# A change to a kernel

A Trainium2 kernel in Tile. Each change is traced through the code before it is run; then its result is given, and at the end why.

## The inputs

From the reference program:

~~~python
D_MODEL = 1024
BATCH = 1
SEQ = 512
DEPTH = 2
GRID_W = 64
CTX_LEN = 256
N_MIXERS = 3
DN_ALPHA = (2 * DEPTH) ** 0.25
DN_BETA = (8 * DEPTH) ** -0.25
LN_EPS = 1e-5
RK_HEAD = 64
RK_HEADS = D_MODEL // RK_HEAD
RK_DECAY_LORA = 64
RK_ICLR_LORA = 64
RK_GATE_LORA = 128
RK_DECAY_SCALE = math.exp(-0.5)
RK_GN_EPS = 64e-5
POOL_WINDOWS = (2, 4, 8, 16)
POOL_GROUP = D_MODEL // len(POOL_WINDOWS)
GDN_HEAD = 128
GDN_HEADS = D_MODEL // GDN_HEAD
GDN_CONV = 4
GDN_CHUNK = 64
GDN_NORM_EPS = 1e-6
GDN_IN = 4 * D_MODEL + 4 * GDN_HEADS
D_FF = 2816
N_EXPERTS = 8
TOP_K = 2
D_FF_EXPERT = 1408
N_RWKV_LAYERS = len(range(0, DEPTH, N_MIXERS))
N_POOL_LAYERS = len(range(1, DEPTH, N_MIXERS))
N_GDN_LAYERS = len(range(2, DEPTH, N_MIXERS))
N_DENSE_LAYERS = len(range(0, DEPTH, 2))
N_MOE_LAYERS = len(range(1, DEPTH, 2))
DEPTH_2 = 1
GLA_HEADS = 4
GLA_VAL_WIDTH = D_MODEL // 2
GLA_DV = GLA_VAL_WIDTH // GLA_HEADS
GLA_DK = GLA_DV // 2
GLA_KEY_WIDTH = GLA_HEADS * GLA_DK
def setup_inputs(seed=0):
    out = dict(first_inputs(seed))
    for name, value in second_inputs(seed + 1).items():
        if name != "x":
            out[name + "_2"] = value
    return out
def setup_inputs(seed=0):
    import zlib
    import numpy as np
    out = dict(_drawn_inputs(seed))
    spreads = {}
    factors = {'ctx': 2.813,
     'c_ctx': 2.87,
     'rk_lnx_b': 4.004,
     'moe_router_b': 3.148,
     'gla_norm_w_2': 9.849,
     'router_group_b_2': 12.626,
     'router_expert_b_2': 13.763,
     'final_norm_w_2': 8.029,
     'rk_k_k': 3.644,
     'norm2_w_2': 3.794}
    for name, (base, spread) in spreads.items():
        noise = np.random.default_rng([zlib.crc32(name.encode()), seed]).standard_normal(out[name].shape)
        drawn = base * np.exp(spread * noise) if base else spread * noise
        out[name] = jnp.asarray(drawn.astype(out[name].dtype))
    for name, factor in factors.items():
        out[name] = (out[name] * factor).astype(out[name].dtype)
    return out
~~~

## The kernel

This version passes the check below. Parts that the changes do not touch are left out, as marked.

~~~python
import itertools
import math
from contextlib import ExitStack
import numpy as np
import concourse.bass as bass
import concourse.tile as tile
from concourse import mybir
F32 = mybir.dt.float32
F32R = mybir.dt.float32r
I32 = mybir.dt.int32
AF = mybir.ActivationFunctionType
OP = mybir.AluOpType
# ... lines 13 to 15 left out
D = 1024
KB = 8
T = 512
NT = 4
TC = 256
TA = T + TC
DN_ALPHA = 4.0 ** 0.25
# ... lines 23 to 25 left out
class K:
# ... lines 27 to 44 left out
    def weights(self, ctx, bufs=3, side=None):
        self.wp = ctx.enter_context(self.tc.tile_pool(reuse_waits="tile", name="wraw", bufs=bufs, side=side))
    def wload(self, src, shape, queue=None):
        w = self.wp.tile(shape, F32, name="wraw")
        (queue or self.nc.sync).dma_start(out=w, in_=src)
        return w
    def split(self, raw, shape, pool=None, name="w", bufs=None, step=None, eng=None, later=False):
        return self.split_into([pool.tile(shape, F32R, name=name + n, bufs=bufs) for n in ("hi", "lo")], raw, step, eng,
                               later)
    def split_into(self, parts, raw, step=None, eng=None, later=False):
        nc = self.nc
        hi, lo = parts
        n = raw.shape[1]
        step = step or n
        for i in range(0, n, step):
            c = slice(i, i + step)
            t = nc.scalar.activation(hi[:, c], raw[:, c], AF.Copy)
            if later:
                self.tc.keep_in_program_order(t)
            (eng or nc.vector).tensor_tensor(out=lo[:, c], in0=raw[:, c], in1=hi[:, c].bitcast(F32), op=OP.subtract)
        return hi, lo
    def mm3(self, ps, l, r, start, stop, later=False):
        nc = self.nc
        t = nc.tensor.matmul(ps, lhsT=l[0], rhs=r[0], start=start, stop=False)
        if later:
            self.tc.keep_in_program_order(t)
        nc.tensor.matmul(ps, lhsT=l[0], rhs=r[1], start=False, stop=False)
        nc.tensor.matmul(ps, lhsT=l[1], rhs=r[0], start=False, stop=stop)
    def rstd(self, var, n, eps):
# ... lines 74 to 76 left out
        nc.scalar.activation(s, var, AF.Sqrt, scale=1.0 / n, bias=self.eps[eps])
# ... lines 78 to 81 left out
        t = self.sm.tile(shape, F32, name="rs_t")
        if shape[1:] == [1]:
            nc.vector.tensor_scalar(out=t, in0=r, scalar1=r, scalar2=v, op0=OP.mult, op1=OP.mult)
        else:
            nc.vector.tensor_tensor(out=t, in0=r, in1=r, op=OP.mult)
            nc.vector.tensor_tensor(out=t, in0=t, in1=v, op=OP.mult)
# ... lines 88 to 95 stand in the diff
FB = DFF // 128
class Affine:
    def __init__(self, k, cols, g, b):
        self.k, self.cols, self.src = k, cols, (g, b)
    def fold(self, pool, sc, sh=None):
        nc = self.k.nc
        g, b = self.cols
        sc2 = pool.tile([128, KB], F32, name="fsc")
        nc.vector.tensor_tensor(out=sc2, in0=g, in1=sc, op=OP.mult)
        if sh is None:
            return sc2
        sh2 = pool.tile([128, KB], F32, name="fsh")
# ... lines 108 to 116 stand in the diff
                if later:
                    k.tc.keep_in_program_order(t)
    def apply(self, x, out=None, eng=None, later=False):
        out, eng = x if out is None else out, eng or self.k.nc.vector
        t = eng.tensor_tensor(out=out, in0=x, in1=self.rows[0], op=OP.mult)
        if later:
            self.k.tc.keep_in_program_order(t)
        eng.tensor_tensor(out=out, in0=out, in1=self.rows[1], op=OP.add)
    def after(self, room, x, s):
        m, r = moments(self.k, room, x, s)
# ... lines 127 to 134 left out
def moments(k, room, x, s):
# ... lines 136 to 140 left out
    nc.scalar.activation(room(), x, AF.Square, bias=m, accum_out=v)
    return m, k.rstd(v, D, LN_EPS)
def normalise(k, room, x, s):
    m, r = moments(k, room, x, s)
    k.nc.vector.tensor_scalar(out=x, in0=x, scalar1=m, scalar2=r, op0=OP.add, op1=OP.mult)
def rms_out(k, x, w, out):
    nc = k.nc
    for xi, t in zip(x, out):
# ... lines 149 to 152 left out
def to_cm(k, pp, pool, x, scale, bias):
    nc = k.nc
    hi, lo = (pool.tile([128, KB, T], F32R, name="h" + n) for n in ("hi", "lo"))
    for tb in (2, 3, 1, 0):
        tok = slice(tb * 128, tb * 128 + 128)
        for kb in range(0, KB, 4):
# ... lines 159 to 162 left out
            for j in range(4):
                nc.scalar.activation(t[:, j], ps[:, j], AF.Identity, scale=scale[:, kb + j:kb + j + 1],
                                     bias=bias[:, kb + j:kb + j + 1])
            nc.vector.tensor_copy(out=hi[:, kb:kb + 4, tok], in_=t)
            nc.vector.tensor_tensor(out=lo[:, kb:kb + 4, tok], in0=t, in1=hi[:, kb:kb + 4, tok].bitcast(F32),
                                    op=OP.subtract)
    return hi, lo
def ffn(k, z, left, x, aff, sc, sh, gt, w1, w3, w2, aside, then):
    nc, tc = k.nc, k.tc
    with ExitStack() as ctx:
        hpool = ctx.enter_context(tc.tile_pool(reuse_waits="tile", name="ffn_h", bufs=1, side="right"))
        sc, sh = aff.fold(hpool, sc, sh)
        with tc.tile_pool(reuse_waits="tile", name="ffn_tp", bufs=2, space=PSUM) as pp:
            h = to_cm(k, pp, hpool, z, sc, sh)
        for tb in (2, 3, 1, 0):
            nc.scalar.activation(x[tb], z[tb], AF.Copy)
        left.close()
        wp = ctx.enter_context(tc.tile_pool(reuse_waits="tile", name="ffn_w", bufs=2))
# ... lines 181 to 184 left out
        steps = (None for a in aside for _ in a(lambda: pool.tile([128, D], F32, name="row", bufs=2),
                                                lambda: pa.tile([128, 512], F32, name="aside")))
        hid = {}
        def up(fb):
            ps = []
            for w in (w1, w3):
                src = w[:, fb * 128:(fb + 1) * 128].rearrange("(kb p) f -> p kb f", p=128)
                raw = k.wload(src, [128, KB, 128])
                s = k.split(raw, [128, KB, 128], pool=wp)
# ... lines 194 to 196 left out
                ps.append(p)
# ... lines 198 to 200 left out
            hi = pool.tile([128, T], F32R, name="hid", bufs=15)
            lo = pool.tile([128, T], F32R, name="hil", bufs=15)
# ... lines 203 to 205 left out
        def down(g, half, tbs, meanwhile):
            ps = {tb: po.tile([128, 512], F32, name="down") for tb in tbs}
            for f0 in range(0, GF, 2):
                n = min(2, GF - f0)
                src = w2[(g * GF + f0) * 128:(g * GF + f0 + n) * 128, half * 512:half * 512 + 512].rearrange(
# ... lines 211 to 215 left out
                for f, tb in order:
                    tok = slice(tb * 128, tb * 128 + 128)
                    hi, lo = hid[g * GF + f0 + f]
# ... lines 219 to 222 left out
        GF = FB // NG
# ... lines 224 to 238 left out
        for _ in steps:
            pass
        steps = iter(())
        then.begin(pool, lambda: [pool.tile([128, T], F32R, name=n, bufs=15) for n in ("hid", "hil")],
# ... lines 243 to 255 left out
        for _ in steps:
# ... lines 257 to 280 left out
def top2(k, pool, keep, l):
# ... lines 282 to 304 left out
    ex = pool.tile([128, NT], F32, name="t2_ex")
# ... lines 306 to 312 left out
class Lists:
    def __init__(self, k, pool, keep, masks, E, tag, hot_tile, blocks=4, rows=128):
# ... lines 315 to 323 left out
        self.dst, self.src = (keep.tile([128, 4, E], I32, name=n) for n in ("d_dst", "d_src"))
        self.sf = [keep.tile([128, NT], F32, name=f"d_sf{i}") for i in range(2)]
        with tc.tile_pool(reuse_waits="tile", name=tag + "dps", bufs=1, space=PSUM) as pp:
# ... lines 327 to 340 left out
        self.slot = pool.tile([128, n * 128], F32, name="slot")
        self.k.nc.gpsimd.iota(self.slot, pattern=[[1, n * 128]], base=0, channel_multiplier=0,
                              allow_small_or_imprecise_dtypes=True)
    def make(self, pool, pp, hot_tile, b0, b1, rows=128):
        k, nc, E, n = self.k, self.k.nc, self.E, b1 - b0
        w = (n - 1) * 128 + rows
        pd = [pp.tile([128, n, E], F32, name=f"d_pd{i}") for i in range(2)]
        for i in range(2):
            hot = hot_tile([128, NT, w])
            for tb in range(NT):
                nc.vector.tensor_scalar(out=hot[:, tb], in0=self.slot[:, b0 * 128:b0 * 128 + w],
# ... lines 352 to 358 left out
        nc.scalar.activation(f, pd[0][:rows], AF.Copy, bias=2.0 * T)
        nc.vector.tensor_tensor(out=f, in0=f, in1=pd[1][:rows], op=OP.add)
        nc.vector.tensor_scalar(out=t, in0=f, scalar1=float(T), scalar2=-float(T), op0=OP.is_ge, op1=OP.mult)
        nc.vector.tensor_tensor(out=self.src[:rows, b0:b1], in0=f, in1=t, op=OP.add)
        nc.vector.tensor_copy(out=self.dst[:rows, b0:b1], in_=f)
    def others(self, b0):
        tc = self.k.tc
        with tc.tile_pool(reuse_waits="tile", name="d_o", bufs=2) as pool, \
                tc.tile_pool(reuse_waits="tile", name="d_op", bufs=1, space=PSUM) as pp:
            self.slots(pool, 4)
            self.make(pool, pp, lambda sh: pool.tile(sh, F32R, name="hot"), b0, 4)
# ... lines 370 to 374 left out
def gather_rows(k, out, rows, idx):
    return k.nc.gpsimd.indirect_dma_start(out=out, out_offset=None, in_=rows,
                                          in_offset=bass.IndirectOffsetOnAxis(ap=idx, axis=0))
# ... lines 378 to 380 left out
def experts(k, ctx, tag, E, NF, xrows, yrows, dst, src, cnt, w1, w3, w2, variants, most, least=0, sums=None):
    nc, tc = k.nc, k.tc
    NFB = NF // 128
    S = 64
    n = -(-NFB // 3)
    widths = [128 * (NFB // n + (i < NFB % n)) for i in range(n)]
    WD = max(widths)
    FH = -(-NFB // 2)
    ahead = sums is not None
    spare = sums and list(sums.x)
    pg = ctx.enter_context(tc.tile_pool(reuse_waits="tile", name=tag + "g", bufs=2, space=PSUM))
    wp = ctx.enter_context(tc.tile_pool(reuse_waits="tile", name=tag + "w", bufs=3))
    hp = ctx.enter_context(tc.tile_pool(reuse_waits="tile", name=tag + "h", bufs=2))
    two = hp.tile([128, S], F32, name="two", bufs=1)
    nc.vector.tensor_tensor(out=two, in0=k.ident[:, 0:S], in1=k.ident[:, S:2 * S], op=OP.add)
    turn = [0, 0]
    def load(src, shape):
        i = turn[0]
        turn[0] += 1
        if i % 5 < 2:
            raw = hp.tile(shape, F32, name=f"raw{turn[1]}", bufs=2)
            nc.sync.dma_start(out=raw, in_=src)
            return raw
        return k.wload(src, shape)
    def parts(src, shape):
        i = turn[0]
        raw = load(src, shape)
        name, bufs = (f"w{turn[1]}", 1) if i % 4 == 0 else ("w", None)
        out = [wp.tile(shape, F32R, name=name + q, bufs=bufs) for q in ("hi", "lo")]
        return k.split_into(out, raw, 1 if i == 0 else None)
    def room(i):
        return hp.tile([128, KB, 256], F32, name=f"xf{i}", bufs=1)
    def places(i):
        r = spare[0:2] if spare else two_rows()
        return r, room(i), spare[2:4] if spare else r, sums and hp.tile([128, 2], F32, name=f"share{i}", bufs=1)
    def two_rows():
        r = room(1).rearrange("p (a b) t -> p a (b t)", a=2)
        return [r[:, i] for i in range(2)]
    def fetch(e, b0, rx):
# ... lines 420 to 426 stand in the diff
            tok = slice(i * 128, i * 128 + 128)
            for q in range(2):
                ps = pg.tile([128, 4, 128], F32, name="tp")
                for j in range(4):
                    kb = q * 4 + j
                    t = nc.tensor.transpose(ps[:, j], r[:, kb * 128:(kb + 1) * 128], k.ident)
                    if later and j == 0:
                        tc.keep_in_program_order(t)
                if sums is None:
                    nc.scalar.activation(rx[1][:, q * 4:q * 4 + 4, tok], ps, AF.Copy)
                else:
                    for j in range(4):
                        kb = q * 4 + j
                        nc.scalar.activation(rx[1][:, kb, tok], ps[:, j], AF.Identity, scale=sums.cols[0][:, kb:kb + 1],
                                             bias=sums.cols[1][:, kb:kb + 1])
# ... lines 442 to 454 left out
    def row_out(out, ps, c, share, on_act):
        if sums:
            r = ps.shape[0]
            nc.vector.scalar_tensor_tensor(out=out, in0=ps, scalar=share[0:r], in1=sums.gt[0:r, c], op0=OP.mult,
                                           op1=OP.mult)
        elif on_act:
            nc.scalar.activation(out, ps, AF.Copy)
        else:
            nc.vector.tensor_copy(out=out, in_=ps)
    class Rows:
        def __init__(self, e, b0, tiles):
            self.e, self.b0, self.tiles = e, b0, tiles
        def __call__(self, i, c):
            return self.tiles[i][:, c]
        def done(self, q, c, sizes):
            if q == 3:
                for i, r in enumerate(sizes):
                    at = (slice(0, r), self.b0 + i, slice(self.e, self.e + 1))
                    if sums:
                        scatter_rows(k, yrows, self.tiles[i][0:r], sums.at[at], compute_op=OP.add)
                    else:
                        scatter_rows(k, yrows, self.tiles[i][0:r], dst[at])
    class LastRows:
        def __init__(self):
            self.now, self.left = {}, None
        def __call__(self, i, c):
            name, bufs = ("silu", 3) if i else (f"gu{c.start // 256 % 2}", 1)
            self.now[i] = hp.tile([128, WD], F32, name=name, bufs=bufs)[:, :256]
            return self.now[i]
        def done(self, q, c, sizes):
            ys = [self.now[i][0:r] for i, r in enumerate(sizes)]
            if self.left:
                self.left()
            self.left = lambda: sums.take(q, c, ys, lambda: pg.tile([128, 2, 256], F32, name="up", bufs=4))
            if q == 3:
                self.left()
    def results(e, b0, rx):
        return LastRows() if sums and e == E - 1 and b0 == 0 else Rows(e, b0, rx[2])
    def whole_weights(e, b0, N, rx, nxt):
        xf = rx[1]
        hid = hp.tile([128, NFB, N], F32, name="hs")
        c0 = 0
        for ci, n in enumerate(widths):
            f0, nf = c0 // 128, n // 128
            ps = []
            for w in (w1, w3):
                ws = w_in(w, e, c0, n, load)
# ... lines 502 to 506 left out
                ps.append(p)
# ... lines 508 to 547 left out
    def body(e, b0, units, rx, nxt):
# ... lines 549 to 554 left out
        for i, half in pieces:
# ... lines 556 to 559 left out
            hs.append(hp.tile([128, NFB, S] if units == 1 else [128, NFB, 2, n], F32 if units == 1 else F32R, name="hs"))
        c0 = 0
        for ci, n in enumerate(widths):
            acts = []
            for i, w in enumerate((w1, w3)):
                ws = w_in(w, e, c0, n, parts)
                for (b, half), x, h in zip(pieces, xs, hs):
# ... lines 567 to 570 left out
                    if half:
# ... lines 572 to 577 left out
                        pt = [pg.tile([128, nf, S], F32, name="tp") for _ in range(2)]
                        for q, t in enumerate((acts.pop(0), g)):
# ... lines 580 to 584 left out
                        else:
                            a = hp.tile([128, WD // 128, S], F32, name="silu", bufs=3)[:, :nf]
# ... lines 587 to 590 left out
                    else:
                        if i == 0:
                            s = hp.tile([128, WD], F32, name="silu", bufs=3)[:, :n]
                            nc.scalar.activation(s, ps, AF.Silu)
                            acts.append(s)
                            continue
                        s = acts.pop(0)
# ... lines 598 to 601 left out
                    nc.scalar.activation(h[:, f0:f0 + nf, 0], a, AF.Copy)
                    nc.vector.tensor_tensor(out=h[:, f0:f0 + nf, 1], in0=a, in1=h[:, f0:f0 + nf, 0].bitcast(F32),
                                            op=OP.subtract)
# ... lines 605 to 607 left out
        ys = results(e, b0, rx)
        if units == 1:
            narrow_out(e, hs[0], ys, sums and rx[3][:, 0:1])
            return
        for q in range(4):
            c = slice(q * 256, q * 256 + 256)
            ws = w_out(e, c, parts)
            for (b, half), h in zip(pieces, hs):
                y = ys(b, c)
                share = sums and rx[3][:, b:b + 1]
# ... lines 618 to 620 left out
                if half:
                    t = hp.tile([S, 256], F32, name="yl", bufs=1)
                    nc.scalar.activation(t, ps[S:2 * S], AF.Copy)
                    nc.vector.tensor_tensor(out=t, in0=ps[0:S], in1=t, op=OP.add)
                    row_out(y[0:S], t, c, share, True)
                else:
                    row_out(y, ps, c, share, q < 3)
# ... lines 628 to 631 left out
    def choose(e, rv, b0, vs, rx, rn):
        if len(vs) == 1:
            if rn:
                fetch(e + 1, 0, rn)
            elif ahead and not b0:
                if vs[0] == 4:
                    rest(e, rv, lambda: now(e, 2))
                sums.begin(room(0))
            body(e, b0, vs[0], rx, lambda: prep(rn, True) if rn else None)
            if rn and vs[0] == 4:
                fetch(e, 2, rx)
                prep(rx)
                rest(e, rv, lambda: rx)
            return
        m = (len(vs) - 1) // 2
        with tc.If(rv < b0 * 128 + int(vs[m] * S) + 1) as c:
            choose(e, rv, b0, vs[:m + 1], rx, rn)
        with c.Else():
            choose(e, rv, b0, vs[m + 1:], rx, rn)
    def now(e, b0):
        rx = places(0)
        fetch(e, b0, rx)
        prep(rx)
        return rx
    def rest(e, rv, rx):
# ... lines 657 to 663 stand in the diff
            rx = rn
        return
    for b0 in (0, 2):
        with tc.If(most > 128 * b0):
            for e in range(E):
                rv = count(e)
                with tc.If(rv > (128 * b0 or least)):
                    choose(e, rv, b0, variants, now(e, b0), None)
class Experts64:
    PARTS, RAWS = 3, 3
    def __init__(self, k, ctx, tag, E, w1, w3, w2):
        self.k, self.E, self.w2 = k, E, w2
        tc = k.tc
        self.todo = [w[e].rearrange("(p kb) f -> p (kb f)", p=128)[:, j * 2048:(j + 1) * 2048]
                     for e in range(E) for w in (w1, w3) for j in range(2)]
        self.rp = ctx.enter_context(tc.tile_pool(reuse_waits="tile", name=tag + "r", bufs=1))
        self.wp = ctx.enter_context(tc.tile_pool(reuse_waits="tile", name=tag + "w", bufs=self.PARTS))
        self.hp = ctx.enter_context(tc.tile_pool(reuse_waits="tile", name=tag + "h", bufs=2))
        self.raw, self.parts, self.w2raw, self.n = [], [], {}, 0
        for _ in range(3 + self.RAWS):
            self.load()
        self.load2(0)
    def place(self):
        self.n += 1
        if self.n % (3 + self.RAWS) < 3:
            return self.k.wp.tile([128, 2048], F32, name="wraw")
        return self.rp.tile([128, 2048], F32, name="raw", bufs=self.RAWS)
    def load(self):
        if self.todo:
            raw = self.place()
            self.k.nc.sync.dma_start(out=raw, in_=self.todo.pop(0))
            self.raw.append(raw.rearrange("p (a b) -> p a b", a=4))
    def load2(self, e):
        self.w2raw[e] = []
        for h in range(2):
            raw = self.place() if e == self.E - 1 else self.hp.tile([128, 2 * D], F32, name="w2raw", bufs=3)
            self.k.nc.sync.dma_start(out=raw, in_=self.w2[e].rearrange("(p fb) n -> p (fb n)", p=128)[
                :, h * 2 * D:(h + 1) * 2 * D])
            self.w2raw[e].append(raw.rearrange("p (a n) -> p a n", a=2))
# ... lines 703 to 708 stand in the diff
        return self.parts.pop(0)
    def run(self, ctx, tag, x, p, xrows, yrows, share, dst, src):
        k, hp, E = self.k, self.hp, self.E
        nc, tc = k.nc, k.tc
        NF, S = 512, 64
        NFB = NF // 128
        pg = ctx.enter_context(tc.tile_pool(reuse_waits="tile", name=tag + "g", bufs=1, space=PSUM))
        two = hp.tile([128, S], F32, name="two", bufs=1)
        nc.vector.tensor_tensor(out=two, in0=k.ident[:, 0:S], in1=k.ident[:, S:2 * S], op=OP.add)
        dst2, src2 = (hp.tile([128, E // 2], I32, name=n, bufs=1) for n in ("dst2", "src2"))
        for j in range(2):
            nc.vector.tensor_copy(out=src2[j * S:j * S + S], in_=src[0:S, 0, j:E:2])
        for j in range(2):
            nc.vector.tensor_copy(out=dst2[j * S:j * S + S], in_=dst[0:S, 0, j:E:2])
        R, X, GU, HID, Y = {}, {}, {}, {}, {}
        def fetch(q):
            R[q] = hp.tile([128, D], F32, name="xr")
            gather_rows(k, R[q], xrows, src2[:, q:q + 1])
        def prep(q):
            r = R.pop(q).rearrange("t (p kb) -> t kb p", kb=KB)
            ps = pg.tile([128, KB, 2, S], F32, name="tp")
            for kb in range(KB):
                nc.tensor.transpose(ps[:, kb].rearrange("p a s -> p (a s)"), r[:, kb], k.ident)
            x = hp.tile([128, KB, 2, 2, S], F32R, name="xx")
            for j in range(2):
                nc.scalar.activation(x[:, :, j, 0], ps[:, :, j], AF.Copy)
                nc.vector.tensor_tensor(out=x[:, :, j, 1], in0=ps[:, :, j], in1=x[:, :, j, 0].bitcast(F32),
                                        op=OP.subtract)
            X[q] = x
        def up(e, i):
# ... lines 739 to 748 left out
            g = hp.tile([128, NF], F32, name=f"gu{i}", bufs=1)
            if i == 0:
                nc.scalar.activation(g, ps, AF.Copy)
# ... lines 752 to 754 left out
        def turn(e):
            ps = pg.tile([128, 2, NFB, S], F32, name="tu")
            for i in range(2):
                g = GU.pop((e, i)).rearrange("t (p f) -> t f p", f=NFB)
                for f in range(NFB):
                    nc.tensor.matmul(ps[:, i, f], lhsT=g[:, f], rhs=two, start=True, stop=True)
            h = hp.tile([128, NFB, S], F32, name="hid")
# ... lines 762 to 764 left out
        def down(e):
            h, raws = HID.pop(e), self.w2raw.pop(e)
            j = e % 2
            if j == 0:
                Y[e // 2] = hp.tile([128, D], F32, name="ye")
# ... lines 770 to 775 left out
            nc.scalar.activation(y[:, 0:512], ps[0:S], AF.Copy)
            nc.vector.tensor_copy(out=y[:, 512:], in_=ps[S:2 * S])
            if j and e < E - 1:
                scatter_rows(k, yrows, Y.pop(e // 2), dst2[:, e // 2:e // 2 + 1])
# ... lines 780 to 794 left out
        for e in range(E):
# ... lines 796 to 808 left out
            if e == E - 2:
                assert not self.todo
                self.load2(E - 1)
            if e % 2 and e + 1 < E:
                prep(e // 2 + 1)
# ... lines 814 to 817 left out
        tc.keep_in_program_order(nc.scalar.activation(root, k.part, AF.Sqrt))
        for tb in range(NT):
            others(tb, rows[tb])
        down(E - 1)
        y = Y.pop(q)
        names = itertools.cycle(("yo", "up0", "yo", "up1"))
        for tb in range(NT):
# ... lines 825 to 830 left out
def rows_of(k, pool, yrows, tb):
    out = []
    for i in range(2):
        r = pool.tile([128, D], F32, name="yrow", bufs=8)
        k.nc.sync.dma_start(out=r, in_=yrows[i * T + tb * 128:i * T + tb * 128 + 128])
        out.append(r)
    return out
def token_rows(k, dram, tag):
    rows = dram.tile([T + 1, D], F32, name=tag + "xrows")
    k.nc.scalar.dma_start(out=rows[T:].rearrange("o (p c) -> (o p) c", p=128), in_=k.zero)
    return rows
def logits(k, rp, pp, x, rw, rb, E, rs):
    nc = k.nc
    lg = rp.tile([128, NT, E], F32, name="lg")
    for tb in range(NT):
        r = rs(tb)
        pl = pp.tile([128, E], F32, name="pl")
        for kb in range(0, KB, 4):
# ... lines 849 to 852 left out
            nc.scalar.activation(t, ps, AF.Copy)
            for j in range(4):
                nc.tensor.matmul(pl, lhsT=t[:, j], rhs=rw[:, kb + j], start=kb + j == 0, stop=kb + j == KB - 1)
        nc.vector.scalar_tensor_tensor(out=lg[:, tb], in0=pl, scalar=r, in1=rb, op0=OP.mult, op1=OP.add)
    return lg
# ... lines 858 to 867 left out
class Moe1:
    E = 8
    def __init__(self, k, ctx, x, aff, ln, sc, sh, gt, router_w, router_b, w1, w3, w2):
        self.k, self.ctx, self.x, self.aff, self.ln, self.sc, self.sh, self.gt = k, ctx, x, aff, ln, sc, sh, gt
        self.rw, self.rb, self.w = router_w, router_b, (w1, w3, w2)
        self.keep = ctx.enter_context(k.tc.tile_pool(reuse_waits="tile", name="moe1", bufs=1, side="right"))
        self.dram = ctx.enter_context(k.tc.tile_pool(reuse_waits="tile", name="moe1d", bufs=1, space=DRAM))
        self.xrows = token_rows(k, self.dram, "m1")
    def prepare(self, pool, wparts, parts, tp, yp):
# ... lines 877 to 879 left out
        self.xres = dram.tile([T + 128, D], F32, name="xres")
        nc.scalar.dma_start(out=self.xres[T:], in_=self.xrows[T:].to_broadcast([128, D]))
        self.share = share_table(k, dram)
        keep = self.keep
        self.cols = self.aff.fold(keep, self.sc(), self.sh())
        rw = pool.tile([128, KB, E], F32, name="rw")
# ... lines 886 to 892 stand in the diff
        nc = k.nc
        tbs = (two, two + 1)
        for tb in tbs:
            nc.sync.dma_start(out=self.xrows[tb * 128:(tb + 1) * 128], in_=x[tb])
        pl = [self.yp()[:, :E] for _ in tbs]
        for kb in range(0, KB, 2):
            ps = self.tp()
            for j in range(2):
                for i, tb in enumerate(tbs):
                    nc.tensor.transpose(ps[:, j * 256 + i * 128:j * 256 + i * 128 + 128],
                                        x[tb][:, (kb + j) * 128:(kb + j + 1) * 128], k.ident)
            t = self.pool.tile([128, 512], F32, name="row", bufs=2)
            nc.scalar.activation(t, ps, AF.Copy)
            for j in range(2):
                for i in range(2):
                    nc.tensor.matmul(pl[i], lhsT=t[:, j * 256 + i * 128:j * 256 + i * 128 + 128], rhs=self.rwt[:, kb + j],
                                     start=kb + j == 0, stop=kb + j == KB - 1)
# ... lines 910 to 918 stand in the diff
        nc, tc = k.nc, k.tc
        with tc.tile_pool(reuse_waits="tile", name="m1_r", bufs=1) as rp:
            masks, self.p = top2(k, rp, keep, self.lg)
            ls = Lists(k, rp, keep, masks, E, "m1", lambda sh: rp.tile(sh, F32R, name="hot", bufs=2))
            dst, src, cnt = ls.dst, ls.src, ls.cnt
        self.ln.load(ctx.enter_context(tc.tile_pool(reuse_waits="tile", name="moe1l", bufs=1)))
        share_out(k, self.share, self.p)
        self.tok = keep.tile([128, 2], F32, name="l_tok")
        nc.vector.tensor_copy(out=self.tok, in_=src[:, 0:2, E - 1])
        self.sums = self.lg[:, :, 0:4]
        self.at = keep.tile([128, 4, E], I32, name="l_at")
        t = keep.tile([128, 4, E], F32, name="l_t")
        nc.vector.tensor_scalar(out=t, in0=src, scalar1=T, scalar2=k.part, op0=OP.is_ge, op1=OP.mult)
        nc.vector.tensor_tensor(out=self.at, in0=src, in1=t, op=OP.add)
        with ExitStack() as ectx:
# ... lines 934 to 939 stand in the diff
        self.ln.after(room, self.x[tb], s)
    def begin(self, room):
        k, x = self.k, self.x
        nc = k.nc
        room = room.rearrange("p (i a) b -> p i (a b)", i=4)
        self.hot = room[:, 0:2]
        nc.gpsimd.iota(room[:, 2], pattern=[[1, T]], base=0, channel_multiplier=0, allow_small_or_imprecise_dtypes=True)
        for i in range(2):
            nc.gpsimd.tensor_scalar(out=self.hot[:, i], in0=room[:, 2], scalar1=self.tok[:, i:i + 1], scalar2=None,
                                    op0=OP.is_equal)
        for tb in range(NT):
            nc.gpsimd.dma_start(out=x[tb], in_=self.xres[tb * 128:(tb + 1) * 128])
    def take(self, q, c, ys, psum):
        nc = self.k.nc
        for two in range(0, NT, 2):
# ... lines 955 to 961 left out
            for j in range(2):
                xc = self.x[two + j][:, c]
                nc.vector.scalar_tensor_tensor(out=xc, in0=ps[:, j], scalar=1.0, in1=xc, op0=OP.mult, op1=OP.add,
                                               accum_out=self.sums[:, two + j, q:q + 1])
def share_table(k, dram):
    share = dram.tile([2 * T + 1, 1], F32, name="share")
    k.nc.scalar.dma_start(out=share[2 * T:], in_=k.zero[0:1, 0:1])
    return share
def share_out(k, share, p):
    for i in range(2):
        k.nc.scalar.dma_start(out=share[i * T:i * T + T].rearrange("(tb p) o -> p (tb o)", p=128), in_=p[i])
def zero_rows(k, dram, name, rest=0, later=False):
# ... lines 974 to 976 left out
    if later:
        k.tc.keep_in_program_order(t)
    rows = dram.tile([2 * T + 1 + rest, D], F32, name=name)
# ... lines 980 to 982 left out
def moe2(k, x, yrows, norm_w, nwc, group_w, group_b, expert_w, expert_b, w1, w3, w2, final_w, out):
# ... lines 984 to 986 left out
    with ExitStack() as ctx:
        pool = ctx.enter_context(tc.tile_pool(reuse_waits="tile", name="moe2", bufs=1))
        dram = ctx.enter_context(tc.tile_pool(reuse_waits="tile", name="moe2d", bufs=1, space=DRAM))
        xrows = token_rows(k, dram, "m2")
        share = share_table(k, dram)
# ... lines 992 to 999 left out
        ex = Experts64(k, ectx, "m2b", E, w1, w3, w2)
        with tc.tile_pool(reuse_waits="tile", name="m2_r", bufs=1) as rp:
# ... lines 1002 to 1004 left out
            for a, b, src in ((0, G, group_b), (G, W, expert_b)):
                nc.scalar.dma_start(out=rb[:, a:b], in_=bass.AP(tensor=src.tensor, offset=src.offset,
                                                               ap=[[0, 128], [1, b - a]]))
            def norm(tb):
                t = ex.hp.tile([128, D], F32, name="ye" if tb < 2 else "xr")
# ... lines 1010 to 1013 left out
                ss = k.sm.tile([128, 1], F32, name="rms_ss")
                nc.vector.tensor_tensor(out=ss, in0=two[:, 0:1], in1=two[:, 1:2], op=OP.add)
                r = k.rstd(ss, D, RMS_EPS)
                nc.vector.scalar_tensor_tensor(out=t, in0=x[tb], scalar=r, in1=nw, op0=OP.mult, op1=OP.mult)
                nc.scalar.dma_start(out=xrows[tb * 128:(tb + 1) * 128], in_=t)
                return r
# ... lines 1020 to 1027 stand in the diff
            mine = gl[:, :, :, None].to_broadcast([128, NT, G, G])
            theirs = gl[:, :, None, :].to_broadcast([128, NT, G, G])
            nc.vector.tensor_tensor(out=gt, in0=theirs, in1=mine, op=OP.is_gt)
            nc.vector.tensor_tensor(out=eq, in0=theirs, in1=mine, op=OP.is_equal)
            nc.vector.tensor_tensor(out=eq, in0=eq, in1=k.lower[:, None, :G, :G].to_broadcast([128, NT, G, G]),
                                    op=OP.mult)
# ... lines 1034 to 1041 left out
            nc.vector.tensor_tensor(out=ge, in0=gl, in1=gm[:, :, None].to_broadcast([128, NT, G]), op=OP.subtract)
# ... lines 1043 to 1047 left out
            el = lg[:, :, G:].rearrange("p t (g e) -> p t g e", g=G)
# ... lines 1049 to 1054 left out
            for i in range(2):
                m = rp.tile([128, NT, G, PG], F32, name=f"e_m{i}")
                nc.vector.tensor_tensor(out=m, in0=m8[i][:, :, None].to_broadcast([128, NT, G, PG]), in1=gsb,
                                        op=OP.mult)
                masks.append(m.rearrange("p t g e -> p t (g e)"))
                nc.vector.tensor_tensor(out=p[i], in0=p[i], in1=gw, op=OP.mult)
# ... lines 1061 to 1066 stand in the diff
        pool = ctx.enter_context(tc.tile_pool(reuse_waits="tile", name="m2_o", bufs=1))
        def done(tb):
            t = pool.tile([128, D], F32, name="out", bufs=NT)
            rms_out(k, [x[tb]], fw, [t])
            nc.sync.dma_start(out=out[tb * 128:(tb + 1) * 128], in_=t)
        for tb in range(NT):
            done(tb)
        with tc.If(most > 64):
            more = zero_rows(k, dram, "m2more", 64)
            ls.others(0)
            nc.gpsimd.iota(dst[0:64, 0], pattern=[[0, E]], base=2 * T + 1, channel_multiplier=1)
            with ExitStack() as ectx:
                experts(k, ectx, "m2", E, 512, xrows, more, dst, src, cnt, w1, w3, w2, (4,), most, least=64)
# ... lines 1080 to 1105 left out
def in_weights(k, wp, w_in, nw):
    halves = lambda *cs: [(q * 4, 4, c0, 512) for c0 in cs for q in range(2)]
    todo = halves(512) + [(0, KB, c0, n) for c0, n in ((0, 256), (256, 256), (1440, 128))]
    todo += halves(1024, 1568, 2080, 2592)
    for kb, nb, c0, n in todo:
        raw = k.wload(w_in[kb * 128:(kb + nb) * 128, c0:c0 + n].rearrange("(kb p) f -> p kb f", p=128), [128, nb, n])
        k.nc.gpsimd.tensor_tensor(out=raw, in0=raw, in1=nw[:, kb:kb + nb, None].to_broadcast([128, nb, n]), op=OP.mult)
        yield k.split(raw, [128, nb, n], pool=wp)
def mixer2(k, x, finish, nw, w_in, wf, bf, wb, bb, gla_norm_w, w_out, rope, attn_bias, triF, triB, aside):
    nc, tc = k.nc, k.tc
    with ExitStack() as ctx:
# ... lines 1117 to 1132 left out
        def decays(turned, room):
            la, e = mixed[:, :, :512], mixed[:, :, 512:]
            for tb in range(NT):
# ... lines 1136 to 1138 left out
                nc.scalar.activation(e[:, tb], e[:, tb], AF.Exp, scale=-1.0)
                nc.scalar.activation(e[:, tb], e[:, tb], AF.Ln, bias=1.0)
                nc.vector.scalar_tensor_tensor(out=la[:, tb], in0=ps, scalar=0.0, in1=e[:, tb], op0=OP.min,
                                               op1=OP.subtract)
            for z, tri in ((0, triF), (1, triB)):
                for p in range(2):
# ... lines 1145 to 1150 left out
                    ex, ei = two[:, :T], two[:, T:]
# ... lines 1152 to 1165 left out
        with tc.tile_pool(reuse_waits="tile", name="mx_u", bufs=1) as up, tc.tile_pool(reuse_waits="tile", name="mx_p", bufs=2, space=PSUM) as pp, \
                tc.tile_pool(reuse_waits="tile", name="mx_w", bufs=2) as wp:
            weights = in_weights(k, wp, w_in, nw)
            hi = up.tile([128, KB, T], F32R, name="uhi")
            lo = up.tile([128, KB, T], F32R, name="ulo")
# ... lines 1171 to 1180 left out
            room = lambda: pp.tile([128, D], F32, name="room", bufs=1)
# ... lines 1182 to 1230 left out
        def linear():
            gp = gctx.enter_context(tc.tile_pool(reuse_waits="tile", name="gla", bufs=1))
            pp = gctx.enter_context(tc.tile_pool(reuse_waits="tile", name="gla_p", bufs=1, space=PSUM))
            st = {}
            for z in range(2):
                for p in range(2):
                    S = gp.tile([128, 8, 128], F32, name=f"st{z}{p}")
# ... lines 1238 to 1296 left out
        def dilated():
            ap_ = actx.enter_context(tc.tile_pool(reuse_waits="tile", name="att", bufs=1, side="right"))
            pp = actx.enter_context(tc.tile_pool(reuse_waits="tile", name="att_p", bufs=2, space=PSUM, side="right"))
# ... lines 1300 to 1321 left out
            for tb in range(NT):
                sums = ap_.tile([128, 8], F32, name="sums", bufs=2)
# ... lines 1324 to 1351 left out
        with tc.tile_pool(reuse_waits="tile", name="mo", bufs=1) as op_, tc.tile_pool(reuse_waits="tile", name="mo_p", bufs=2, space=PSUM) as pp, \
                tc.tile_pool(reuse_waits="tile", name="mo_w", bufs=2) as wp:
            hi, lo = [], []
# ... lines 1355 to 1376 left out
C = 64
# ... lines 1378 to 1382 left out
    same = cp.tile([128, 128], F32, name="same")
# ... lines 1384 to 1386 left out
    k.same = same
# ... lines 1388 to 1404 left out
        rows = v.shape[0] * KB
# ... lines 1406 to 1413 left out
def rwkv(k, ctx, x_dram, ctx_dram, first, turns, P, triF, triB, gt_row, aside=()):
    nc, tc = k.nc, k.tc
    pool = ctx.enter_context(tc.tile_pool(reuse_waits="tile", name="rw", bufs=1))
    dram = ctx.enter_context(tc.tile_pool(reuse_waits="tile", name="rwd", bufs=1, space=DRAM))
# ... lines 1418 to 1427 left out
def rw_project(k, x_dram, ctx_dram, first, turns, P, col, hg, F, aside, scan):
    nc, tc = k.nc, k.tc
    KK, KA, A0 = 6, 7, 9
    with ExitStack() as ctx, ExitStack() as most:
        k.weights(ctx, bufs=3, side="right")
        last = ctx.enter_context(tc.tile_pool(reuse_waits="tile", name="rp_l", bufs=1, side="right"))
        wp = ctx.enter_context(tc.tile_pool(reuse_waits="tile", name="rp_w", bufs=2, side="right"))
        pr = ctx.enter_context(tc.tile_pool(reuse_waits="tile", name="rp_r", bufs=4, space=PSUM, side="right"))
        pool = most.enter_context(tc.tile_pool(reuse_waits="tile", name="rp", bufs=1))
        pp = most.enter_context(tc.tile_pool(reuse_waits="tile", name="rp_p", bufs=4, space=PSUM))
# ... lines 1438 to 1458 left out
        aff = first(places + places[:2], places[2], lambda: pr.tile([128, 512], F32, name="pr"),
# ... lines 1460 to 1516 left out
        def parts(m, t0):
            out = []
            for kb in range(KB):
                xm = mixed(m, kb, t0)
                hi = last.tile([128, TA], F32R, name="xhi", bufs=8)
                lo = last.tile([128, TA], F32R, name="xlo", bufs=8)
# ... lines 1523 to 1640 left out
        for _ in steps:
            pass
class Scan:
# ... lines 1644 to 1646 left out
    def begin(self):
        next(self.steps)
# ... lines 1649 to 1652 left out
def rw_scan(k, ctx, units, P, col, hg, F, tris, Out):
# ... lines 1654 to 1656 left out
    GS = 4
    GT = GS * C
    if True:
        pool = ctx.enter_context(tc.tile_pool(reuse_waits="tile", name="rs", bufs=1))
        dram = ctx.enter_context(tc.tile_pool(reuse_waits="tile", name="rsd", bufs=2, space=DRAM))
        pp = ctx.enter_context(tc.tile_pool(reuse_waits="tile", name="rs_p", bufs=1, space=PSUM))
        ring0, right = (ctx.enter_context(ExitStack()) for _ in range(2))
        rings = [ring0.enter_context(tc.tile_pool(reuse_waits="tile", name="rs_0", bufs=4))]
# ... lines 1665 to 1679 left out
        def four(g, z, grp, p):
# ... lines 1681 to 1692 left out
            b0, kd, kk, rt = bk[:, :, 0], bk[:, :, 1], kr[:, :, 0], kr[:, :, 1]
            AR = g["ring"].tile([128, 2, GS, 2, C], F32, name="AR")
            BK = pool.tile([128, 2, GS, 2, C], F32, name="BK", bufs=1)
# ... lines 1696 to 1757 left out
        def invert(g):
# ... lines 1759 to 1765 left out
            for eng, cs, tmp in ((nc.vector, range(n), pool.tile([128, 182], F32, name="ta", bufs=1)),
                                 (nc.gpsimd, range(n, 32), pool.tile([128, 256], F32, name="tb", bufs=1))):
# ... lines 1768 to 1810 left out
        def chain(g, two, end):
# ... lines 1812 to 1823 left out
            for n, i in enumerate(order):
# ... lines 1825 to 1829 left out
                for p in range(two, two + 2):
# ... lines 1831 to 1833 left out
                    for b in range(2):
                        S = state[z][:, 2 * p + b]
# ... lines 1836 to 1889 left out
        def before(two, tb):
            cs = slice(two * 256, two * 256 + 512)
            tok = slice(tb * 128, tb * 128 + 128)
            lg = pool.tile([128, 2, GS, 2, C], F32, name="BK", bufs=1).rearrange("p a b c d -> p a (b c d)")
# ... lines 1894 to 1948 left out
        rings.append(right.enter_context(tc.tile_pool(reuse_waits="tile", name="rs_1", bufs=4, side="right")))
# ... lines 1950 to 1975 left out
        drain(out.second(1))
        yield out
class Out:
    def __init__(self, k, x_dram, w_o, gt_row, pool, ps, room):
        self.k, self.x, self.w, self.pool, self.ps, self.room = k, x_dram, w_o, pool, ps, room
# ... lines 1981 to 1983 left out
        self.sums = pool.tile([128, NT, 4], F32, name="sums")
    def fetch(self, tbs, kbs, mixed):
        nc = self.k.nc
        for tb in tbs:
            nc.sync.dma_start(out=self.z[tb][:, :kbs * 128], in_=mixed[tb, :, :kbs * 128])
        for tb in tbs:
            for kb in range(0, kbs, 4):
                self.turn(tb, kb, self.z[tb][:, kb * 128:kb * 128 + 512])
            nc.scalar.dma_start(out=self.z[tb], in_=self.x[tb * 128:(tb + 1) * 128])
    def turn(self, tb, kb, rows):
# ... lines 1994 to 1997 left out
        hi, lo = (t[:, kb:kb + 4, tb % 2 * 128:tb % 2 * 128 + 128] for t in self.m)
        nc.scalar.activation(hi, ps, AF.Copy)
        nc.vector.tensor_tensor(out=lo, in0=ps, in1=hi.bitcast(F32), op=OP.subtract)
    def weights(self, q, c, eng=None):
        k = self.k
        raw = self.pool.tile([128, 4, 256], F32, name="raw", bufs=2)
        k.nc.sync.dma_start(out=raw, in_=self.w[q * 512:(q + 1) * 512, c].rearrange("(kb p) f -> p kb f", p=128))
        return k.split(raw, [128, 4, 256], pool=self.pool, bufs=2, eng=eng)
# ... lines 2006 to 2015 left out
    def first(self, mixed):
        nc = self.k.nc
        tbs = (2, 3)
# ... lines 2019 to 2030 left out
        for tb in tbs:
            self.norm(tb)
            yield
    def second(self, q, mixed=None):
        if mixed is not None:
            self.fetch((1, 0), KB // 2, mixed)
            yield
        for i in range(4):
            c = slice(i * 256, i * 256 + 256)
            w = self.weights(q, c)
            for tb in (1, 0):
                ps = self.ps()[:, :256]
                self.product(ps, tb, q, w, True, True)
                gated(self.k, self.pool, self.z[tb][:, c], ps, self.gt[:, c], 1.0 if q else DN_ALPHA,
                      self.sums[:, tb, i:i + 1])
                yield
        if q:
            for tb in (1, 0):
                self.norm(tb)
def pool_consts():
    out = np.zeros((4, 128, 128), np.float32)
    for g, w in enumerate((2, 4, 8, 16)):
        for t in range(64):
            lo, hi = max(t - w // 2, 0), min(t + w // 2, 64)
# ... lines 2055 to 2058 left out
class Ada:
    def __init__(self, k, ctx, c, c_ctx, ada_w, ada_b):
        self.k, self.w, self.b = k, ada_w, ada_b
        nc, tc = k.nc, k.tc
        self.keep = ctx.enter_context(tc.tile_pool(reuse_waits="tile", name="ada", bufs=1))
        dram = ctx.enter_context(tc.tile_pool(reuse_waits="tile", name="adad", bufs=1, space=DRAM))
# ... lines 2065 to 2069 left out
        with tc.tile_pool(reuse_waits="tile", name="ada0", bufs=1) as p, tc.tile_pool(reuse_waits="tile", name="ada0p", bufs=1, space=PSUM) as pp:
# ... lines 2071 to 2087 left out
        for kb, raw in enumerate(places):
# ... lines 2089 to 2145 left out
def norms(k, ctx, brief, g, b, more):
    keep = ctx.enter_context(k.tc.tile_pool(reuse_waits="tile", name="norms", bufs=1))
# ... lines 2148 to 2152 left out
class PoolMixer:
    def __init__(self, k, xt, aff, sc, gt_row, pool_w, pool_scale, pool_mix):
        self.k, self.xt, self.aff, self.sc, self.gt_row = k, xt, aff, sc, gt_row
        self.w, self.scale, self.mix = pool_w, pool_scale, pool_mix
    def begin(self, pool, wparts, room, tp, yp):
        k = self.k
        nc = k.nc
        self.pool, self.room, self.tp, self.yp = pool, room, tp, yp
        gt = self.gt_row(pool)
        t = k.rows(pool, self.scale, name="row", bufs=2)
        nc.vector.tensor_tensor(out=gt, in0=gt, in1=t, op=OP.mult)
        self.aff.load(pool, DN_ALPHA)
        sc = self.aff.fold(pool, self.sc())
        self.mt = pool.tile([128, 4, 128], F32, name="mix")
        nc.sync.dma_start(out=self.mt, in_=self.mix.rearrange("g s t -> s g t"))
        self.ws = []
        for gi in range(4):
            raw = k.wload(self.w[gi].rearrange("(kb p) n -> p kb n", p=128), [128, 2, 256])
            for j in range(2):
                nc.vector.scalar_tensor_tensor(out=raw[:, j], in0=raw[:, j], scalar=sc[:, 2 * gi + j:2 * gi + j + 1],
                                               in1=gt[:, gi * 256:gi * 256 + 256], op0=OP.mult, op1=OP.mult)
            self.ws.append([w.rearrange("p (a b) -> p a b", a=2) for w in k.split_into(wparts(), raw.rearrange(
                "p a b -> p (a b)"))])
    def steps(self, two):
        k, xt = self.k, self.xt
        nc = k.nc
        hi, lo = (self.room[0][:, :, i * 256:i * 256 + 256] for i in range(2))
        res = self.room[1].bitcast(F32).rearrange("p (a b) t -> p a (b t)", a=4)
        tbs = (two, two + 1)
        for i, tb in enumerate(tbs):
# ... lines 2183 to 2192 left out
        for i, tb in enumerate(tbs):
# ... lines 2194 to 2207 left out
class Then:
    def __init__(self, first, second):
        self.first, self.second = first, second
    def begin(self, *a):
        self.first.begin(*a)
        self.second.prepare(*a)
# ... lines 2214 to 2218 left out
def whole(tc, A, out):
    with ExitStack() as ctx:
# ... lines 2221 to 2231 left out
        dram = ctx.enter_context(tc.tile_pool(reuse_waits="tile", name="top_d", bufs=1, space=DRAM))
# ... lines 2233 to 2274 left out
~~~

## The check

Each version is built for the chip and then run in the instruction-level simulator with its race detector on. The run must end, and the outputs must be finite and agree with the reference within bounds. A version can fail by a data race, a semaphore race, a deadlock, NaN or inf, wrong values, a read of memory that it has not written, or a refusal by the build. The simulator fills memory that was never written with NaN and refuses most reads of bytes that still belong to an earlier tile. Tile gives a tile its slot at its first write; tiles of one tag take their slots in the order in which the code first writes them, while other ready work may be reordered; a deadlock over slots is found when the kernel is built.

## Change 1, to the kernel above

~~~diff
--- before.py
+++ after.py
@@ -88,8 +88,8 @@
         nc.vector.tensor_scalar(out=t, in0=t, scalar1=-0.5, scalar2=1.5, op0=OP.mult, op1=OP.add)
         nc.vector.tensor_tensor(out=r, in0=r, in1=t, op=OP.mult)
         return r
-    def rows(self, pool, src, n=D, name="rows", bufs=None):
-        t = pool.tile([128, n], F32, name=name, bufs=bufs)
+    def rows(self, pool, src, n=D, name="rows", bufs=None, out=None):
+        t = pool.tile([128, n], F32, name=name, bufs=bufs) if out is None else out
         self.nc.scalar.dma_start(out=t, in_=bass.AP(tensor=src.tensor, offset=src.offset, ap=[[0, 128], [1, n]]))
         return t
 DFF = 2816
@@ -108,9 +108,9 @@
         nc.vector.tensor_tensor(out=sh2, in0=b, in1=sc, op=OP.mult)
         nc.vector.tensor_tensor(out=sh2, in0=sh2, in1=sh, op=OP.add)
         return sc2, sh2
-    def load(self, pool, scale=1.0, tag="", later=False):
+    def load(self, pool, scale=1.0, later=False, rooms=None):
         k = self.k
-        self.rows = [k.rows(pool, v, name=n + tag) for v, n in zip(self.src, ("lg", "lb"))]
+        self.rows = [k.rows(pool, v, name=n, out=r) for v, n, r in zip(self.src, ("lg", "lb"), rooms or (None, None))]
         if scale != 1.0:
             for r in self.rows:
                 t = k.nc.vector.tensor_scalar(out=r, in0=r, scalar1=scale, scalar2=None, op0=OP.mult)
@@ -420,7 +420,7 @@
         for i, r in enumerate(rx[0]):
             gather_rows(k, r, xrows, src[:, b0 + i, e:e + 1])
             if sums:
-                gather_rows(k, rx[3][:, i:i + 1], sums.share, dst[:, b0 + i, e:e + 1])
+                tc.keep_in_program_order(gather_rows(k, rx[3][:, i:i + 1], sums.share, dst[:, b0 + i, e:e + 1]))
         nc.gpsimd.memset(rx[1][:, 0, 0:1], 0.0)
     def prep(rx, later=False):
         for i, r in enumerate(rx[0]):
@@ -657,7 +657,12 @@
         with tc.If(rv > 256):
             choose(e, rv, 2, variants, rx(), None)
     if ahead:
-        rx = now(0, 0)
+        r = two_rows()
+        rx = r, room(0), spare[2:4], hp.tile([128, 2], F32, name="share0", bufs=1)
+        fetch(0, 0, rx)
+        w = k.wp.tile([128, 2, D], F32, name="wraw")
+        sums.affine([w[:, i] for i in range(2)])
+        prep(rx)
         for e in range(E):
             rn = places((e + 1) % 2) if e + 1 < E else None
             choose(e, count(e), 0, variants, rx, rn)
@@ -703,6 +708,20 @@
     def split(self, **a):
         self.parts.append(self.k.split(self.raw.pop(0), [128, 4, 512], pool=self.wp, **a))
         self.load()
+    def begin(self):
+        k, todo = self.k, []
+        for _ in range(self.PARTS):
+            raw = self.raw.pop(0)
+            hi, lo = (self.wp.tile([128, 4, 512], F32R, name="w" + n) for n in ("hi", "lo"))
+            k.tc.keep_in_program_order(k.nc.scalar.activation(hi, raw, AF.Copy))
+            self.parts.append((hi, lo))
+            todo.append((hi, lo, raw))
+        def rest():
+            for hi, lo, raw in todo:
+                k.tc.keep_in_program_order(k.nc.vector.tensor_tensor(out=lo, in0=raw, in1=hi.bitcast(F32),
+                                                                     op=OP.subtract))
+                self.load()
+        return rest
     def next(self):
         if not self.parts:
             self.split(**({} if self.todo or len(self.raw) > 2 else {"step": 1}))
@@ -886,7 +905,6 @@
         nc.sync.dma_start(out=rw, in_=self.rw.rearrange("(kb p) e -> p kb e", p=128))
         self.rbt, self.rwt = fold_router(k, pool, tp(), k.rows(pool, self.rb, n=E, name="rb"), rw, *self.cols)
         self.lg = keep.tile([128, NT, E], F32, name="lg")
-        self.aff.load(pool, DN_ALPHA, "2")
         self.pool, self.tp, self.yp = pool, tp, yp
     def steps(self, two):
         k, x, E = self.k, self.x, self.E
@@ -910,9 +928,6 @@
             yield
         for tb, q in zip(tbs, pl):
             nc.vector.tensor_tensor(out=self.lg[:, tb], in0=q, in1=self.rbt, op=OP.add)
-        for tb in tbs:
-            self.aff.apply(x[tb], eng=nc.gpsimd)
-            nc.sync.dma_start(out=self.xres[tb * 128:(tb + 1) * 128], in_=x[tb])
         yield
     def run(self):
         k, x, E, ctx, keep = self.k, self.x, self.E, self.ctx, self.keep
@@ -934,6 +949,11 @@
             self.gt = self.gt(ectx.enter_context(tc.tile_pool(reuse_waits="tile", name="moe1k", bufs=1)))
             experts(k, ectx, "m1", E, 1408, self.xrows, self.xres, dst, src, cnt, *self.w, (1, 2, 2.25, 2.5, 3, 4),
                     largest(k, keep, cnt), sums=self)
+    def affine(self, rooms):
+        self.aff.load(None, DN_ALPHA, later=True, rooms=rooms)
+        for tb in range(NT):
+            self.aff.apply(self.x[tb], later=True)
+            self.k.nc.sync.dma_start(out=self.xres[tb * 128:(tb + 1) * 128], in_=self.x[tb])
     def finish(self, room, tb):
         s = self.k.sm.tile([128, 1], F32, name="ln_s1")
         self.k.nc.vector.tensor_reduce(out=s, in_=self.sums[:, tb], axis=AX.X, op=OP.add)
@@ -1020,8 +1040,7 @@
             with tc.tile_pool(reuse_waits="tile", name="m2_sq", bufs=2, space=PSUM, side="right") as sp, \
                     tc.tile_pool(reuse_waits="tile", name="m2_tp", bufs=2, space=PSUM) as pp:
                 lg = logits(k, rp, pp, x, rw, rb, W, norm)
-            for _ in range(ex.PARTS):
-                ex.split(step=1, eng=nc.gpsimd, later=True)
+            second = ex.begin()
             gl = lg[:, :, :G]
             gt = rp.tile([128, NT, G, G], F32, name="g_gt")
             eq = rp.tile([128, NT, G, G], F32, name="g_eq")
@@ -1061,6 +1080,7 @@
             ls = Lists(k, rp, pool, masks, E, "m2", lambda sh: ex.hp.tile(sh, F32R, name="xx"), 1, 64)
             dst, src, cnt = ls.dst, ls.src, ls.cnt
         share_out(k, share, p)
+        second()
         most = largest(k, pool, cnt)
         with ectx:
             ex.run(ectx, "m2b", x, p, xrows, yrows, share, dst, src)
~~~

### Trace

1. The hunks, in order.
- `rows`: optional `out`, a caller's SBUF view as DMA destination.
- `Affine.load`: `tag` goes, `rooms` comes; rows may land in given views.
- `fetch`: the share gather on GpSimd is kept in program order.
- `ahead` start: expert 0 gathers into `two_rows()` (tag `xf1`), takes `share0`, and a `wraw` tile [128, 2, 1024] carries the affine rows; `sums.affine` runs before `prep`.
- `Experts64.begin`: three hi copies now, three lo subtractions and three `load()` calls later; tags `whi`, `wlo`, `wraw`, `raw`.
- `Moe1.prepare`: the load of `lg2`, `lb2` goes.
- `Moe1.steps`: the GpSimd affine on `x[tb]` and the store to `xres` go.
- `Moe1.affine`: new; load, apply on VectorE, store to `xres`.
- `moe2`: `ex.begin()` replaces three GpSimd splits; `second()` follows `share_out`.

2. `load` signature. `PoolMixer.begin` calls `self.aff.load(pool, DN_ALPHA)` and `run` calls `self.ln.load(pool)`; both give `rooms=None`, so names stay `lg`, `lb`. In `affine`, `pool` is None, but `out` is given, so `pool.tile` is never evaluated. No printed caller passes a third positional argument.

3. The new `wraw` tile. 2 x 1024 x 4 = 8192 bytes per partition, equal to `Experts64.place`'s [128, 2048] tile of that tag; the pool open during moe1 is created in left-out lines. `w[:, 0]` and `w[:, 1]` are each written whole by a ScalarE-queue DMA, fp32 to fp32, no cast, then scaled in place by `DN_ALPHA`. Readers: eight `tensor_tensor` in `apply`, tb 0 to 3. Do they need a later `wraw` tile? They need only `x[tb]` and `w`. In `load`, turns 0 and 1 use `raw{turn[1]}`, turn 2 is the first `k.wload`, written after `w`. The slot frees after tb 3, so no cycle forms. `lg2` and `lb2` (8 KiB) leave the ffn pool, and no tag grows.

4. Is the affine applied once, after its readers? `steps` reads `x[tb]` for `xrows` and the logit transposes, as before. `spare = list(sums.x)` holds the x tiles. The old `now(0, 0)` gathered into `spare[0:2]`, which would now destroy x[0], x[1] before `apply`; the new code gathers into `xf1` instead. The first overwrite of x[0], x[1] is `fetch(1, 0, rn)` inside `choose(0, ...)`, after the `xres` stores read them, a write-after-read on the same tiles that Tile tracks. x[2], x[3] are written as results `rx[2]` in `body`, also later. `xres` rows 0 to 511 are written for tb 0..3 before the first `scatter_rows(... compute_op=OP.add)`; the DRAM tile carries that dependency. Values: x·(g·alpha) + b·alpha, the same formula on VectorE, with both inputs starting at partition 0.

5. Slots of `xf0` and `xf1`, each `bufs=1`. Tile A is `two_rows()` on `xf1`, first written by the gathers of `fetch(0, 0, rx)`. Tile B is `room(0)` on `xf0`, touched by `nc.gpsimd.memset(rx[1][:, 0, 0:1], 0.0)` and filled by `prep`. A view: [128, 8, 256] as a=2, (4·256) = 1024 columns, 128 rows of D each, both written whole. `prep` transposes A, i = 0, 1, eight blocks each: A's last reader. Trip e=0: `places(1)` makes tile C on `xf1`; `spare` is non-empty, so `two_rows` is not called. C's first write is the memset in `fetch(1, 0, rn)`, inside the `If`. Does C wait on something behind it? A's readers are all traced before the `If`, and an `If` block is scheduled as a unit, so A is free at entry. Trip e=1: `rn = places(0)`, new `xf0` tile after B, whose readers lie in trip 0. Trip 7: `rn` is None, `sums.begin(room(0))` takes `xf0` while rx sits in `xf1`; the parity is unchanged by the diff.

6. Trip 0 with variant 4: `fetch(e, 2, rx)` regathers into `rx[0]`, and `prep(rx)` rereads it. In the old code `rx[0]` was x[0], x[1]; now, for e=0, it is A, on `xf1`. The same leaf begins with `fetch(e + 1, 0, rn)`, which first writes C. Order in that leaf: memset C, `body` with `prep(rn, True)` filling C inside it, gather into A, `prep` reads A, `rest`. C is read in trip 1. Does `xf1` hold both? It has `bufs=1`, one slot of 8 x 256 x 4 = 8192 bytes.

7. This corrects step 5: A's last reader is not the first `prep`. Is the leaf traced? `variants` is (1, 2, 2.25, 2.5, 3, 4); m=2 gives the upper list (2.5, 3, 4), m=1 leaves (4,) in the `Else`. With e=0 < 7, `rn` is set, so `if rn and vs[0] == 4` holds at trace time, whatever the counts at run time. A's release depends on all its accessors, among them that late gather and the transposes. C needs the slot at its memset, a GpSimd instruction written before the late GpSimd gathers. Could reordering let A's late use go first? `fetch(e, 2, rx)` writes `rx[3]` (`share0`), which `body` reads in `row_out`, and `prep(rx)` overwrites B, which `body` reads at its start. The share gather is now pinned by `keep_in_program_order`. `prep(rn, True)` pins the first of each four transposes with `later`; A's late transposes on TensorE come after them in written order. In the leaves 1 to 3, traced earlier, C is first written while A's release still waits for A's accessors in the variant-4 leaf: no instruction in those blocks frees the slot. C waits for A, and A's remaining accessors come after C's first write. That is a cycle over one slot.

8. `Experts64.begin`, briefly. `place` for n=1..6 gives wraw, wraw, raw, raw, raw, wraw. `begin` pops n=1, 2, 3 and writes three `whi` (3 slots). `rest` reads each raw and then loads n=7 (wraw), 8 (wraw), 9 (raw), each after the subtraction that frees its slot. `lo` is written before `ex.run` reads `parts`. ScalarE Copy into F32R and VectorE subtract match `split_into`'s operands. The raws are held longer, but the printed lines between use no `wraw`. Removed GpSimd splits wrote only their own tiles.

9. Weighing. Steps 2, 3, 4 and 8 close. Steps 6 and 7 give two live tiles of a one-slot tag inside trip 0, independent of data, and a deadlock over slots shows when the kernel is built, before any value or stale read. Lines 657 onward print no second buffer for `xf1`. A refused stale read would need the build to pass and expert 0 to exceed 192 rows, so it ranks lower. The forecast is a deadlock found at build.

Verdict before the run: it deadlocks (chance of passing: 14 in 100).

### Result

The version deadlocked.

~~~text
DeadlockException: Deadlock detected!
Tile xf1_13515 (needed by I-13525, BassTileConditionalBlock from kernel.py::647) is waiting for a slot of tag 'xf1' (without tag= or offset=, a tile's tag is its name) of pool 'm1h' (bufs=1); all of that tag's slots are held by xf1_13446.
If the tiles on a line above must be live at the same time, raise bufs= for their tag or give some of them another tag.
  line 2291, in kernel: with _tile.TileContext(nc, schedule_with_timeline_sim=True) as tc:
~~~

## Trying a fix

Steps 6 and 7 name it: `xf1_13515` is tile C, wanted by the conditional block from line 647; `xf1_13446` is A, holding the one slot of `m1h` (bufs=1). Late gathers must use `spare[0:2]` again, so A ends with the first `prep`.

~~~diff
--- before.py
+++ after.py
@@ -664,4 +664,5 @@
         sums.affine([w[:, i] for i in range(2)])
         prep(rx)
+        rx = (spare[0:2], *rx[1:])
         for e in range(E):
             rn = places((e + 1) % 2) if e + 1 < E else None
~~~

After the patch no branch names A, so its release precedes every `If` and C gets the slot of `xf1`. The late gather lands in x[0] and x[1], as in the passing kernel, after the `xres` stores that read them. No tile or byte is added. The remaining risk is a hidden second fault: the longer-held `wraw` slots, the pinned order in `Experts64.begin`, or left-out lines that use `rx[0]`. That risk looks modest. Chance of passing: 83 in 100.

The patched version passed the check.

The run confirms that the patched version builds and agrees with the reference in the simulator; it was not run on a chip. The patch cures the fault for the check: after the first `prep`, nothing accesses the `xf1` tile of `two_rows()`. It adds no buffer and keeps the whole change; the late gather goes to x[0], x[1] as before the change. The hunks were run only together, so none is proven by itself.

## Why change 1 failed

A tile keeps its slot until its last accessor, and the lines of every leaf of a `tc.If` are traced whatever the counts are. Here one conditional block first writes C and later accesses A, which was written before the block and still holds the only slot of the tag. Tiles that are made and finished inside one block, such as the `yl` tiles of `body`, can take turns on one slot. The message states the rule: tiles live at the same time need more `bufs` or another tag. Before the change `now(0, 0)` took `rx[0]` from `spare[0:2]`, so the late gather touched no `xf` tile.

On a chip. The build stops while the instructions are being ordered, so no program exists and nothing reaches a chip.

The trace in hindsight. Steps 6 and 7 decided it: the variant-4 leaf reuses `rx[0]`, now an `xf1` tile, while `places(1)` needs the only slot. Step 5 was false in "A's last reader", "A's readers are all traced before the `If`" and "so A is free at entry"; step 7 corrected it for the last reader. The message puts the wait on the whole conditional block, so step 7's pinned orders inside the leaf were not needed. Step 3 rested on left-out lines for the `wraw` pool. The patched version keeps the lines of steps 2, 3, 4 and 8 and passes, so those lines brought no fault that the check finds; step 9's stale read goes with the patch.

To carry over. When a change moves an entry of a tuple such as `rx` onto a tile of a `bufs=1` tag, follow the tuple into every branch of the `tc.If` blocks it is passed to. Where a block first writes the next tile of that tag, check that the earlier tile, if it was written before the block, has no access left in the block or after it. With more slots, count at least the tiles that are live at the same time against `bufs`.
